# A change to a kernel

A Trainium2 kernel in Tile. Each change is traced through the code before it is run; then its result is given, and at the end why.

## The inputs

From the reference program:

~~~python
D_MODEL = 2048
BATCH = 1
SEQ = 512
DEPTH = 1
HEAD_DIM = 128
N_HEADS_A = D_MODEL // 256
N_KV_A = max(1, N_HEADS_A // 4)
N_HEADS_B = D_MODEL // 256
GRID_W = 64
NA_ROWS = 8
NA_COLS = 16
Q_BLOCK = 128
ROPE_THETA = 10000.0
ROPE_AXIS_DIM = HEAD_DIM // 2
D_FF = -(-(8 * D_MODEL) // (3 * 256)) * 256
NORM_EPS = 1e-6
IN_SPLITS = (
    N_HEADS_A * HEAD_DIM,
    N_KV_A * HEAD_DIM,
    N_KV_A * HEAD_DIM,
    N_HEADS_B * HEAD_DIM,
    N_HEADS_B * HEAD_DIM,
    N_HEADS_B * HEAD_DIM,
    D_MODEL,
    D_MODEL,
)
D_IN = sum(IN_SPLITS)
kernel_name = "hybrid_gqa_natten_gated_encoder_block"
_drawn_inputs = setup_inputs
def setup_inputs(seed: int = 0) -> dict:
    key = jax.random.key(seed)
    ks = jax.random.split(key, 20)
    f32 = jnp.float32
    D = D_MODEL
    def w(k, shape, fan_in):
        return jax.random.normal(k, shape, f32) * (fan_in ** -0.5)
    def gain(k, shape):
        return 1.0 + 0.05 * jax.random.normal(k, shape, f32)
    return {
        "x": jax.random.normal(ks[0], (BATCH, SEQ, D), f32),
        "c": jax.random.normal(ks[1], (BATCH, D), f32),
        "w_ada": w(ks[2], (DEPTH, D, 6 * D), D) * 0.5,
        "b_ada": 0.02 * jax.random.normal(ks[3], (DEPTH, 6 * D), f32),
        "norm1_w": gain(ks[4], (DEPTH, D)),
        "w_in": w(ks[5], (DEPTH, D, D_IN), D),
        "q_norm_w": gain(ks[6], (DEPTH, HEAD_DIM)),
        "k_norm_w": gain(ks[7], (DEPTH, HEAD_DIM)),
        "nat_rpb": 0.1 * jax.random.normal(ks[8], (DEPTH, N_HEADS_B, 2 * NA_ROWS - 1, 2 * NA_COLS - 1), f32),
        "w_oa": w(ks[9], (DEPTH, N_HEADS_A * HEAD_DIM, D), N_HEADS_A * HEAD_DIM),
        "w_ob": w(ks[10], (DEPTH, N_HEADS_B * HEAD_DIM, D), N_HEADS_B * HEAD_DIM),
        "w_out": w(ks[11], (DEPTH, D, D), D),
        "norm2_w": gain(ks[12], (DEPTH, D)),
        "w_ffn_gate": w(ks[13], (DEPTH, D, D_FF), D),
        "w_ffn_up": w(ks[14], (DEPTH, D, D_FF), D),
        "w_ffn_down": w(ks[15], (DEPTH, D_FF, D), D_FF),
        "final_w": gain(ks[16], (D,)),
    }
def setup_inputs(seed=0):
    import zlib
    import numpy as np
    out = dict(_drawn_inputs(seed))
    spreads = {}
    factors = {'b_ada': 3.074,
     'norm1_w': 8.0,
     'q_norm_w': 8.0,
     'k_norm_w': 8.0,
     'nat_rpb': 8.0,
     'norm2_w': 3.782}
    for name, (base, spread) in spreads.items():
        noise = np.random.default_rng([zlib.crc32(name.encode()), seed]).standard_normal(out[name].shape)
        drawn = base * np.exp(spread * noise) if base else spread * noise
        out[name] = __import__('jax').numpy.asarray(drawn.astype(out[name].dtype))
    for name, factor in factors.items():
        out[name] = (out[name] * factor).astype(out[name].dtype)
    return out
~~~

## The kernel

This version passes the check below. Parts that the changes do not touch are left out, as marked.

~~~python
import functools
import itertools
from contextlib import ExitStack
import numpy as np
import concourse.bass as bass
import concourse.tile as tile
from concourse import mybir
from concourse._compat import with_exitstack
from concourse.masks import make_identity
F32 = mybir.dt.float32
F32R = mybir.dt.float32r
AF = mybir.ActivationFunctionType
ALU = mybir.AluOpType
AX = mybir.AxisListType
P = 128
D = 2048
T = 512
NT = T // P
KT = D // P
HD = 128
GRID_W = 64
ROWS = T // GRID_W
WIN = 16
HALF = WIN // 2
DFF = 5632
FT = DFF // P
EPS = 1e-6
SCALE = HD ** -0.5
NEG = -1.0e30
QA, KA, VA, QB, KB, VB, GA, GB = 0, 1024, 1280, 1536, 2560, 3584, 4608, 6656
RPB_R, RPB_C = 2 * ROWS - 1, 2 * WIN - 1
TB_PAD = 240
TB_LEN = 945
TB_RUN = 720
def token_order(a):
    n, d = a.shape
    return np.ascontiguousarray(a.reshape(ROWS, GRID_W, d).transpose(1, 0, 2)).reshape(n, d)
def grid_order(a):
    n, d = a.shape
    return np.ascontiguousarray(a.reshape(GRID_W, ROWS, d).transpose(1, 0, 2)).reshape(n, d)
def rope_tables():
    t = np.arange(T)
    row = (t // GRID_W).astype(np.float32)
    col = (t % GRID_W).astype(np.float32)
    ax = HD // 2
    inv = (np.float32(10000.0) ** (-np.arange(0, ax, 2, dtype=np.float32) / np.float32(ax))).astype(np.float32)
    ang = np.concatenate([row[:, None] * inv[None], col[:, None] * inv[None]], axis=-1).astype(np.float32)
    cos = np.repeat(np.cos(ang).astype(np.float32), 2, axis=1)
    sin = np.repeat(np.sin(ang).astype(np.float32), 2, axis=1)
    sin[:, 0::2] *= -1.0
    both = np.concatenate([token_order(cos), token_order(sin)], axis=1)
    return np.ascontiguousarray(both.reshape(NT, P, 2 * HD).transpose(1, 0, 2)).reshape(P, NT * 2 * HD)
def window_masks():
    def block(i, b0, b1):
        m = np.full((P, (b1 - b0) * P), NEG, np.float32)
        for p in range(P):
            col = i * WIN + p // ROWS
            cs = min(max(col - HALF, 0), GRID_W - WIN)
            for kc in range((i + b0) * WIN, (i + b1) * WIN):
                if cs <= kc < cs + WIN:
                    o = (kc - (i + b0) * WIN) * ROWS
                    m[p, o:o + ROWS] = 0.0
        return m
    return np.concatenate([block(1, -1, 2), block(0, 0, 2), block(NT - 1, -1, 1)], axis=1)
@with_exitstack
def encoder_block(ctx: ExitStack, tc, xp, c, w_mod, w_gmod, b_ada, norm1_w, w_in, q_norm_w, k_norm_w, tb,
                  w_oa, w_ob, w_out, norm2_w, w_gate, w_up, w_down, final_w, rope, wmask, out):
    nc = tc.nc
    V, S, G = nc.vector, nc.scalar, nc.gpsimd
    const = ctx.enter_context(tc.tile_pool(name="const", bufs=1))
    small = ctx.enter_context(tc.tile_pool(name="small", bufs=4))
    ps = ctx.enter_context(tc.tile_pool(name="ps", bufs=1, space=bass.MemoryType.PSUM))
    edge = ctx.enter_context(tc.tile_pool(name="edge", bufs=1, side="right"))
    edge.tile([P, 56], F32, name="edge")
    wp = tc.alloc_tile_pool(name="wp", bufs=3, side="right")
    io = tc.alloc_tile_pool(name="io", bufs=3, side="right")
    wbufs = {"raw": 4, "w": 3, "pad": 0, "at": 0}
    def wtile(tag):
        at = wbufs["at"]
        return wp.tile([P, 1024 + wbufs["pad"]], F32R, tag=tag, name=tag, bufs=wbufs["w"])[:, at:at + 1024]
    dram = ctx.enter_context(tc.tile_pool(name="dram", bufs=1, space=bass.MemoryType.DRAM))
    def bank(tag):
        return ps.tile([P, 512], F32, tag=tag, name=tag, bufs={"mm": 4, "S": 2, "T": 1, "Y": 1}[tag])
    const.tile([P, 88], F32, name="left_edge")
    ident = const.tile([P, P], F32, name="ident")
    make_identity(nc, ident)
    ones = const.tile([P, P], F32, name="ones")
    V.memset(ones, 1.0)
    ones_r = const.tile([P, P], F32R, name="ones_r")
    V.tensor_copy(ones_r, ones)
    def split(hi, lo, src, eng=V):
        ins = S.activation(hi, src, AF.Copy)
        if wbufs.get("pin"):
            tc.keep_in_program_order(ins)
        eng.tensor_sub(lo, src, hi)
    def pair(pool, tag, width, bufs):
        return (pool.tile([P, width], F32R, tag=tag + "h", name=tag + "h", bufs=bufs),
                pool.tile([P, width], F32R, tag=tag + "l", name=tag + "l", bufs=bufs))
    def mm3(o, lh, ll, rh, rl, start, stop, **kw):
        nc.tensor.matmul(o, lh, rh, start=start, stop=False, **kw)
        nc.tensor.matmul(o, lh, rl, start=False, stop=False, **kw)
        nc.tensor.matmul(o, ll, rh, start=False, stop=stop, **kw)
    def unit(w, k0, nk, c0, ncol, buf=()):
        pool, tag, bufs = buf or (wp, "raw", wbufs["raw"])
        raw = pool.tile([P, 1024], F32, tag=tag, name=tag, bufs=bufs)
        r3 = raw[:, :nk * ncol].rearrange("p (k n) -> p k n", k=nk)
        nc.sync.dma_start(r3, w[k0 * P:(k0 + nk) * P, c0:c0 + ncol].rearrange("(k p) n -> p k n", p=P))
        return raw[:, :nk * ncol], r3
    def wsplit(w, k0, nk, c0, ncol, eng=V):
        raw, _ = unit(w, k0, nk, c0, ncol)
        hi, lo = wtile("whi"), wtile("wlo")
        split(hi[:, :nk * ncol], lo[:, :nk * ncol], raw, eng)
        v = lambda t: t[:, :nk * ncol].rearrange("p (k n) -> p k n", k=nk)
        return v(hi), v(lo)
    bg = []
    later = []
    between = []
    def step():
        if between:
            (between.pop(0) or (lambda: None))()
    def pump():
        while later:
            later.pop(0)()
        if bg:
            try:
                next(bg[0])
            except StopIteration:
                bg.pop(0)
                pump()
    def form1(ws, c0, g, xs, banks, evac, eng=V):
        nk = 8 // g
        n = len(xs)
        for k0 in range(0, n, nk):
# ... lines 134 to 143 left out
        for wi, bs in enumerate(banks):
            for j in range(g):
                evac(wi, j, bs[j])
    def form2(w, c0, xs, evac, r0=0, eng=V, tiles=range(NT), tags=("mm",) * NT):
        n = len(xs)
        banks = {i: bank(t) for i, t in zip(tiles, tags)}
        for k0 in range(0, n, 2):
# ... lines 151 to 161 left out
    def rsqrt_mean(ssq, n, width):
        ms = small.tile([P, 24], F32, tag="ms", name="ms")[:, :width]
        r = small.tile([P, 24], F32, tag="rr", name="rr")[:, :width]
        t = small.tile([P, 24], F32, tag="rt", name="rt")[:, :width]
        V.tensor_scalar(ms, ssq, 1.0 / n, EPS, op0=ALU.mult, op1=ALU.add)
        S.activation(t, ms, AF.Sqrt)
        V.reciprocal(r, t)
        V.tensor_mul(t, r, r)
        V.tensor_mul(t, t, ms)
        V.tensor_scalar(t, t, -0.5, 1.5, op0=ALU.mult, op1=ALU.add)
        V.tensor_mul(r, r, t)
        return r
    def square(src, acc):
        junk = io.tile([P, 512], F32, tag="io", name="junk")
        S.activation(junk, src, AF.Square, accum_out=acc)
    def row_rstd(acc):
        ssq = small.tile([P, 1], F32, tag="ssq", name="ssq")
        V.reduce_sum(ssq, acc, axis=AX.X)
        return rsqrt_mean(ssq, D, 1)
    p_h = tc.alloc_tile_pool(name="p_h", bufs=1, side="left")
    p_cb = tc.alloc_tile_pool(name="p_cb", bufs=1, side="left")
    cb = p_cb.tile([P, D], F32, name="cb")
    p_q = tc.alloc_tile_pool(name="p_q", bufs=1, side="left")
    p_x = tc.alloc_tile_pool(name="p_x", bufs=1, side="right")
    vrow = io.tile([P, 512], F32, tag="io", name="vrow")[:112, :P]
    row = lambda ap: ap.rearrange("o (k p) -> (o k) p", p=P)
    crow = p_x.tile([1, D], F32, name="crow")
    nc.scalar.dma_start(crow, c)
    nc.scalar.dma_start(vrow[0:16], row(c))
    nc.scalar.dma_start(vrow[16:32], row(norm1_w))
    nc.scalar.dma_start(vrow[32:48], row(norm2_w))
    nc.scalar.dma_start(vrow[48:80], row(b_ada[:, 0:2 * D]))
    nc.scalar.dma_start(vrow[80:112], row(b_ada[:, 3 * D:5 * D]))
    vps = bank("Y")
    nc.tensor.transpose(vps[:, :112], vrow, ident[:112, :112])
    vec = const.tile([P, 112], F32, name="vec")
    V.tensor_copy(vec, vps[:, :112])
    cact = const.tile([P, KT], F32, name="cact")
    S.activation(cact, vec[:, 0:16], AF.Silu)
    n1, n2 = vec[:, 16:32], vec[:, 32:48]
    b_sh1, b_sc1, b_sh2, b_sc2 = (vec[:, 48 + 16 * i:64 + 16 * i] for i in range(4))
    s1 = const.tile([P, KT], F32, name="s1")
    t1 = const.tile([P, KT], F32, name="t1")
    s2 = const.tile([P, KT], F32, name="s2")
    t2 = const.tile([P, KT], F32, name="t2")
    for b_s in (b_sc1, b_sc2):
        V.tensor_scalar(b_s, b_s, 1.0, None, op0=ALU.add)
    abuf = []
    def gate_sums(g, q, acc):
        G.memset(acc, 0.0)
        col = (2 + 3 * g) * D + q * 512
        nc.sync.dma_start(acc[0:1, :], b_ada[:, col:col + 512])
        for k0 in range(0, KT, 2):
            _, r3 = unit(w_gmod, k0, 2, g * D + q * 512, 512, abuf)
            for e in range(2):
                tc.keep_in_program_order(V.scalar_tensor_tensor(
                    acc, r3[:, e], cact[:, k0 + e:k0 + e + 1], acc, op0=ALU.mult, op1=ALU.add))
            yield
    def gate_row(dst, q, acc, tag):
        hi, lo = (io.tile([P, 512], F32R, tag="io", name="ada_s") for _ in range(2))
        split(hi, lo, acc)
        y = bank(tag)
        nc.tensor.matmul(y, ones_r, hi, start=True, stop=False)
        nc.tensor.matmul(y, ones_r, lo, start=False, stop=True)
        o = io.tile([P, 512], F32, tag="io", name="ada_o")
        S.activation(o[0:1, :], y[0:1, :], AF.Copy)
        nc.sync.dma_start(dst[q], o[0:1, :])
    def gate1(q):
        acc = io.tile([P, 512], F32, tag="acc", name="acc", bufs=2)
        yield from gate_sums(0, q, acc)
        yield
        yield
        gate_row(g1_d, q, acc, "Y")
        yield
    def c_rows(cb, crow):
        for q in range(4):
            b = bank("S")
            nc.tensor.matmul(b, ones[0:1, :], crow[:, q * 512:(q + 1) * 512], start=True, stop=True)
            S.activation(cb[:, q * 512:(q + 1) * 512], b, AF.Silu)
    def ada_mod(m, k, cb, to, pool, tag, bufs):
        s, b_s, nw, t, b_t = to
        y = small.tile([P, 2, 2], F32, tag="mod", name="mod")
        for j in range(2):
            r0 = (2 * m + 1 - j) * D + k * P
            for e in range(2):
                es = slice(e * 1024, (e + 1) * 1024)
                raw = pool.tile([P, 1024], F32, tag=tag, name="araw", bufs=bufs)
                nc.sync.dma_start(raw, w_mod[r0:r0 + P, es])
                tc.keep_in_program_order(V.scalar_tensor_tensor(
                    raw, raw, 1.0, cb[:, es], op0=ALU.mult, op1=ALU.mult, accum_out=y[:, e, j:j + 1]))
                if j == 0 or e == 0:
                    yield
        with tc.high_priority():
            z = small.tile([P, 2], F32, tag="modz", name="modz")
            V.tensor_add(z, y[:, 0], y[:, 1])
            V.scalar_tensor_tensor(s[:, k:k + 1], z[:, 0:1], b_s[:, k:k + 1], nw[:, k:k + 1], op0=ALU.add, op1=ALU.mult)
            V.tensor_add(t[:, k:k + 1], z[:, 1:2], b_t[:, k:k + 1])
        yield
    def rows(dst, src):
        for q in range(4):
            nc.sync.dma_start(dst[:, q * 512:(q + 1) * 512], src[q].partition_broadcast(P).rearrange("p o d -> p (o d)"))
    st = lambda dt: p_q.tile([P, 512], dt, tag="st", name="st", bufs=2 * NT)
    q_acc = [st(F32) for _ in range(NT)]
    rp = p_q.tile([P, NT, 2, HD], F32, name="rp")
    xplace = {(i, q): f"h{8 + 2 * q + i // 2}{'hl'[i % 2]}" for i in range(NT) for q in range(3)}
    xt = [[p_h.tile([P, 512], F32, tag=xplace[i, q], name=f"xt{i}{q}") if q < 3 else
           p_x.tile([P, 512], F32, name=f"xt{i}{q}") for q in range(4)] for i in range(NT)]
    c_rows(cb, crow)
    ssq4 = small.tile([P, NT], F32, tag="ssq4", name="ssq4", bufs=1)
    mv = small.tile([P, NT, 2], F32, tag="mv", name="mv", bufs=1)
    sq = small.tile([P, NT, 2], F32, tag="sq", name="sq", bufs=1)
    for i in range(NT):
        bn = small.tile([P, 2, 6], F32, tag="bn", name="bn")
        for q in (2, 0, 3, 1):
            nc.sync.dma_start(xt[i][q], xp[i * P:(i + 1) * P, q * 512:(q + 1) * 512])
            if q < 2:
                square(xt[i][q], sq[:, i, q:q + 1])
            else:
                V.bn_stats(bn[:, q - 2], xt[i][q])
        V.bn_aggr(mv[:, i], bn)
    V.tensor_mul(ssq4, mv[:, :, 0], mv[:, :, 0])
    V.tensor_add(ssq4, ssq4, mv[:, :, 1])
    V.scalar_tensor_tensor(ssq4, ssq4, 1024.0, sq[:, :, 0], op0=ALU.mult, op1=ALU.add)
    V.tensor_add(ssq4, ssq4, sq[:, :, 1])
    r4 = rsqrt_mean(ssq4, D, NT)
    def scale_x(q):
        for i in range(NT):
            if q == 0 or i % 2:
                S.activation(xt[i][q], xt[i][q], AF.Copy, scale=r4[:, i:i + 1])
            else:
                V.tensor_scalar(xt[i][q], xt[i][q], r4[:, i:i + 1], None, op0=ALU.mult)
    scale_x(0)
    hT = []
    sg_a = [dram.tile([P, T], F32, name=f"sga{j}") for j in range(KT)]
    sg_b = [dram.tile([P, T], F32, name=f"sgb{j}") for j in range(KT)]
    keep = {GA + 512 * n: sg_a[4 * n:4 * n + 4] for n in range(4)}
    accs = {QA: q_acc} | {c0: [p_x.tile([P, T], F32, name=f"acc{c0}_{j}") for j in range(4)] for c0 in keep}
    EARLY, MID, LATE = (0, 1, 2, 4, 8, 12, 16), (0, 2, 4, 8, 12, 16), (0, 4, 8, 12, 16)
    kv_b = [bank("mm") for _ in range(NT)]
    turn = itertools.cycle("SST")
    def ada1(k):
        for _ in ada_mod(0, k, cb, (s1, b_sc1, n1, t1, b_sh1), p_x, "araw", 4):
            pass
    def h_tile(k):
        with tc.high_priority():
            tp = bank("Y")
            for i in range(NT):
                nc.tensor.transpose(tp[:, i * P:(i + 1) * P], xt[i][k // 4][:, k % 4 * P:(k % 4 + 1) * P], ident)
            hf = io.tile([P, T], F32, tag="io", name="hf")
            S.activation(hf, tp, AF.Identity, scale=s1[:, k:k + 1], bias=t1[:, k:k + 1])
            hT.append(pair(p_h, f"h{k}", T, 1))
            split(*hT[k], hf)
    kv = []
    for k in range(KT):
        if k % 2 == 0:
            whi, wlo = wsplit(w_in, k, 2, KA, 512)
        if k == 0:
            ada1(0)
        if k % 4 == 1 and k < 13:
            scale_x(k // 4 + 1)
        h_tile(k)
        if k == 0:
            ada1(1)
        for i in range(NT):
            sl = slice(i * P, (i + 1) * P)
            mm3(kv_b[i], hT[k][0][:, sl], hT[k][1][:, sl], whi[:, k % 2], wlo[:, k % 2], k == 0, k == KT - 1)
# ... lines 328 to 331 left out
        for c0, acc in accs.items():
            ends = {QA: EARLY, GA: MID}.get(c0, LATE)
            if k + 1 not in ends:
                continue
            a0 = ends[ends.index(k + 1) - 1]
            ws = {}
            for k0 in range(a0, k + 1, 2):
                m = min(2, k + 1 - k0)
                hi, lo = wsplit(w_in, k0, m, c0, 512)
                ws.update({k0 + e: (hi[:, e], lo[:, e]) for e in range(m)})
            for i in range(4):
                sl = slice(i * P, (i + 1) * P)
                b = bank(next(turn))
                for kk in range(a0, k + 1):
                    (wh, wl), (hh, hl) = ws[kk], hT[kk]
                    if c0 == QA:
                        mm3(b, hh[:, sl], hl[:, sl], wh, wl, kk == a0, kk == k)
                    else:
                        mm3(b, wh[:, sl], wl[:, sl], hh, hl, kk == a0, kk == k)
                if a0 == 0:
                    S.activation(acc[i], b, AF.Copy)
                else:
                    V.tensor_add(acc[i], acc[i], b)
                if k == KT - 1 and c0 in keep:
                    nc.sync.dma_start(keep[c0][i], acc[i])
        if k + 2 < KT:
            ada1(k + 2)
    p_x.release()
    def keep_gate(dst):
        def evac(w, j, b):
            o = io.tile([P, T], F32, tag="go", name="go", bufs=2)
            V.tensor_copy(o, b)
            nc.sync.dma_start(dst[j], o)
        return evac
    def gates(dst, base, j0, j1, eng=V):
        for j in range(j0, j1, 2):
            form1([w_in], base + j * P, 2, hT, [[bank("mm"), bank("mm")]], keep_gate(dst[j:]), eng)
    p_a = tc.alloc_tile_pool(name="p_a", bufs=1, side="right")
    nc.sync.dma_start(rp, rope.rearrange("p (i s d) -> p i s d", i=NT, s=2))
    nw = {}
    for nm, w in (("q", q_norm_w), ("k", k_norm_w)):
        nw[nm] = p_q.tile([P, HD], F32, name=f"nw{nm}")
        nc.sync.dma_start(nw[nm], w.partition_broadcast(P).rearrange("p o d -> p (o d)"))
    def head_ssq(src, nh, acc):
        for h in range(nh):
            junk = io.tile([P, 512], F32, tag="io", name="junk")[:, :HD]
            S.activation(junk, src[:, h * HD:(h + 1) * HD], AF.Square, accum_out=acc[:, h:h + 1])
    def norm_rope(src, nh, i, r, w, dst):
# ... lines 380 to 382 left out
        a, b, rot = (p_a.tile([P, 512], F32, tag="rt", name="rt", bufs=3) for _ in range(3))
# ... lines 384 to 390 left out
        tp = bank("T")
        for h in range(nh):
            nc.tensor.transpose(tp[:, h * P:(h + 1) * P], a[:, h * HD:(h + 1) * HD], ident)
        hi, lo = (d.rearrange("p (h t) -> p h t", h=nh)[:, :, i * P:(i + 1) * P] for d in dst)
        split(hi, lo, h3(tp))
    kT = pair(p_a, "k", 2 * T, 1)
    def rstds(srcs, nh):
        ssq = small.tile([P, 16], F32, tag="ssq16", name="ssq16")[:, :NT * nh]
        for i, src in enumerate(srcs):
            head_ssq(src, nh, ssq[:, nh * i:nh * i + nh])
        r = rsqrt_mean(ssq, HD, NT * nh)
        return [r[:, nh * i:nh * i + nh] for i in range(NT)]
# ... lines 403 to 409 left out
    q1 = [p_a.tile([P, 512], F32, tag="q1", name="q1", bufs=NT) for _ in range(NT)]
# ... lines 411 to 417 left out
    y_d = [dram.tile([P, T], F32, name=f"y{h}") for h in range(16)]
    def keep_y(h, yb):
        o = io.tile([P, T], F32, tag="y", name="yo", bufs=2)
        S.activation(o, yb, AF.Copy)
        nc.scalar.dma_start(y_d[h], o)
    def softmax(pool, src, scale, w, bufs=2):
        mx = small.tile([P, 1], F32, tag="mx", name="mx")
        V.reduce_max(mx, src, axis=AX.X)
        V.tensor_scalar(mx, mx, -scale, None, op0=ALU.mult)
        e = pool.tile([P, 512], F32, tag="e", name="e", bufs=bufs)[:, :w]
        sm = small.tile([P, 1], F32, tag="sm", name="sm")
        S.activation(e, src, AF.Exp, bias=mx, scale=scale, accum_out=sm)
        rs = small.tile([P, 1], F32, tag="rs", name="rs")
# ... lines 431 to 469 left out
    g1_d = [dram.tile([1, 512], F32, name=f"g1d{q}") for q in range(4)]
    g2_d = [dram.tile([1, 512], F32, name=f"g2d{q}") for q in range(4)]
    p_ar = tc.alloc_tile_pool(name="p_ar", bufs=1, side="right")
# ... lines 473 to 476 left out
    p_b = tc.alloc_tile_pool(name="p_b", bufs=1, side="right")
    msk = p_b.tile([P, 7 * P], F32, name="msk")
    nc.sync.dma_start(msk, wmask)
    KR = [(0, 2), (0, 3), (1, 4), (2, 4)]
    MS = [3 * P, 0, 0, 5 * P]
    def bias_of(h):
        raw = p_b.tile([P, 768], F32, tag="braw", name="braw", bufs=1)[:, :TB_RUN]
# ... lines 484 to 486 left out
        bm = p_b.tile([P, 7 * P], F32, tag="bm", name="bm", bufs=2)
# ... lines 488 to 494 left out
    def att_b(h, q, k, v, vs):
        bm = bias_of(h)
        pt = [t.rearrange("p (k q) -> p k q", k=NT) for t in pair(p_b, "pt", NT * T, 1)]
        for i in range(NT):
# ... lines 499 to 504 left out
            s = p_b.tile([P, 384], F32, tag="sb", name="sb", bufs=2)[:, :w]
# ... lines 506 to 513 left out
        for n, kk in enumerate((1, 2, 0, 3)):
# ... lines 515 to 531 left out
    p_y = tc.alloc_tile_pool(name="p_y", bufs=1, side="right")
    yT = [pair(p_y, f"y{k}", T, 1) for k in range(KT)]
    for h in range(KT):
        yr = p_y.tile([P, T], F32, tag="yr", name="yr", bufs=2)
# ... lines 536 to 540 left out
    gpool = tc.alloc_tile_pool(name="gpool", bufs=1, side="left")
    gate = gpool.tile([P, D], F32, name="gate1")
    p_m = tc.alloc_tile_pool(name="p_m", bufs=1, side="left")
    mT = [pair(p_m, f"m{k}", T, 1) for k in range(KT)]
    def gated(src, dst):
        def evac(w, j, b):
            g = io.tile([P, T], F32, tag="io", name="g")
            nc.sync.dma_start(g, src[j])
            S.activation(g, g, AF.Sigmoid)
            o = p_y.tile([P, T], F32, tag="o", name="o", bufs=4)
            V.tensor_mul(o, g, b)
            dst.append(o)
        return evac
# ... lines 554 to 560 left out
    x2_d = dram.tile([P, NT, D], F32, name="x2d")
    sqp = [small.tile([P, 2, 4], F32, tag=f"sq{n}", name=f"sq{n}", bufs=1) for n in range(2)]
    sq2 = [sqp[i // 2][:, i % 2] for i in range(NT)]
    x2, n3, p_r, p_z = [], [], None, None
    def switch():
# ... lines 566 to 573 left out
        wp = tc.alloc_tile_pool(name="wf", bufs=1, side="right", reuse_waits="tile")
        io = tc.alloc_tile_pool(name="io2", bufs=3, side="right", reuse_waits="tile")
        wbufs.update(raw=5, w=5, pad=64)
        p_z = tc.alloc_tile_pool(name="p_z", bufs=1, side="right", reuse_waits="tile")
        p_r = tc.alloc_tile_pool(name="p_r", bufs=1, side="right", reuse_waits="tile")
        x2.extend(p_r.tile([P, D], F32, tag=f"x{i}", name=f"x{i}") for i in range(NT))
        n3.extend(p_r.tile([P, 512], F32, tag=f"n{i}", name=f"n{i}") for i in range(NT))
    def load_x():
        rows(gate, g1_d)
        for i in range(NT):
            nc.sync.dma_start(x2[i], xp[i * P:(i + 1) * P, :])
    between.extend((None, switch))
    between.extend((load_x,))
    def residual(cc, g, ssq, eng, keep=None):
        cs = slice(cc * 512, (cc + 1) * 512)
        def evac(i, b):
            o = io.tile([P, 512], F32, tag="io", name="ro")
            V.tensor_mul(o, b, g[:, cs])
            eng.tensor_add(x2[i][:, cs], x2[i][:, cs], o)
            if ssq:
                square(x2[i][:, cs], ssq[i][:, cc:cc + 1])
            if keep is not None:
                nc.sync.dma_start(keep[:, i, cs], x2[i][:, cs])
        return evac
    OTHER = ("S", "S", "T", "Y")
    for cc in range(3):
        form2(w_out, cc * 512, mT, residual(cc, gate, sq2, G, x2_d), tags=OTHER if cc % 2 else ("mm",) * NT)
    ORDER = (1, 2, 3, 5, 6, 7, 4)
    HALVES = ((1,), (2, 3), (5, 6), (7, 4)), ((1,), (2, 4), (5, 6), (7, 3))
    BANK = {1: "mm", 2: "mm", 3: "mm", 5: "mm", 6: "S", 7: "S", 4: "Y"}
    def form_pool(name, side):
        return tc.alloc_tile_pool(name=name, bufs=1, side=side, reuse_waits="tile")
    def half(t, n=2):
        return t.rearrange("p (a q n) -> p a q n", q=2, n=256) if n == 2 else t.rearrange("p (q n) -> p q n", q=2)
    def split7(parts, tiles, kinds):
        d = {}
        for (src, views), (hi, lo), rs in zip(parts, tiles, kinds):
            split(hi, lo, src)
            for r, v in zip(rs, views):
                d[r] = (v(hi), v(lo))
        return d
    def wforms(w, k0, c0):
# ... lines 616 to 619 left out
        (_, b11, b12), (r1, b21, b22) = rt
        ta = wp.tile([P, 1024], F32, tag="ta", name="ta", bufs=2)
        tb = wp.tile([P, 1024], F32, tag="tb", name="tb", bufs=1)
        t1, t2_ = (half(ta)[:, a] for a in range(2))
# ... lines 624 to 628 left out
        hl = [[wtile(t) for t in ("whi", "wlo")] for _ in range(4)]
# ... lines 630 to 634 left out
    def group7(wsrc, xs, order, dst):
# ... lines 636 to 648 left out
        with tc.high_priority():
            p1 = io.tile([P, 512], F32, tag="io", name="p1").rearrange("p (c n) -> p c n", c=2)
# ... lines 651 to 658 left out
    SU = KT // 4
    FU = FT // 4
    def raw_tile(name):
        return wp.tile([P, 1024], F32, tag="raw", name=name, bufs=wbufs["raw"])
    turn = itertools.cycle("SST")
    blk = lambda t: t.rearrange("p (q n) -> p q n", q=2)
    hx = {s: {} for s in range(SU)}
    eo = {}
    def h2_half(s, t, e, tiles):
        eo[s, t] = e
        for a in range(2):
# ... lines 670 to 682 left out
        for a, r, (hi, lo) in zip(range(2), ((1, 2), ("21", 4))[t], tiles):
            split(hi, lo, e[:, a * 512:(a + 1) * 512])
            hx[s][r] = (blk(hi), blk(lo))
    def normed(n):
        ssq = small.tile([P, 2], F32, tag="ssq2", name="ssq2")
        V.reduce_sum(ssq, sqp[n], axis=AX.X)
        r = rsqrt_mean(ssq, D, 2)
        for c0, c1 in ((0, 512), (512, 1536), (1536, D)):
# ... lines 691 to 698 left out
    def two(pool, tag):
        return [pool.tile([P, 512], F32R, tag=tag + t, name=tag + t) for t in "hl"]
    def last_group(pr):
        form2(w_out, 3 * 512, mT, lambda i, b: residual(3, gate, sq2, V if i % 2 else G, x2_d)(i, b), tiles=pr,
              tags=("mm", "mm") if pr[0] else ("S", "S"))
        normed(pr[0] // 2)
    def early(s):
        e = p_z.tile([P, 1024], F32, tag="ze", name="ze") if s == 0 else raw_tile("eo")
        h2_half(s, 0, e, [two(p_z, f"z{s}{a}") for a in range(2)])
    last_group((0, 1))
    wu = {}
    def w_units(s):
        wbufs["at"] = 16
        for e in range(2):
            wu[s, e] = wsplit(w_gate, 4 * s + 2 * e, 2, 0, 512)
# ... lines 714 to 719 left out
    xt2 = {(s, n): [f_a.tile([P, 1024], F32R, tag=f"x{s}{n}{t}", name=f"x{s}{n}{t}") for t in "hl"]
           for s in range(SU - 1) for n in (2, 3) if (s, n) != (2, 3)}
    def s_forms(s):
        e0, e1 = eo.pop((s, 0)), eo.pop((s, 1))
        a11, a12, a21, a22 = e0[:, :512], e0[:, 512:], e1[:, :512], e1[:, 512:]
        sa = wp.tile([P, 1024], F32, tag="ta", name="sa", bufs=2)
        sb = wp.tile([P, 1024], F32, tag="tb", name="sb", bufs=1)
# ... lines 727 to 730 left out
        for n, src, rs in ((2, sa, (5, 6)), (3, sb, (7, 3))):
            if (s, n) not in xt2:
                xt2[s, n] = [(f_a if s < SU - 1 else fb[0]).tile([P, 1024], F32R, tag=f"x{s}{n}{t}", name=f"x{s}{n}{t}")
# ... lines 734 to 739 left out
    def classical(s, t, part=(0, 1)):
        for f2 in part:
            for e in range(2):
                hi, lo = wu[s, e]
                xh, xl = hx[s][((1, 2), ("21", 4))[t][e]]
                for q in range(2):
                    for f in (2 * f2, 2 * f2 + 1):
                        fs = slice(f * P, (f + 1) * P)
                        first, last = (s, e, q, t) == (0, 0, 0, 0), (s, e, q) == (SU - 1, 1, 1)
                        mm3(banks[f][:, t * 256:(t + 1) * 256], hi[:, q, fs], lo[:, q, fs], xh[:, q], xl[:, q],
                            first, last, skip_group_check=True)
    def p21(s):
        if s < 2:
            t = f_a.tile([P, 1024], F32R, tag=f"x23{'hl'[s]}", name=f"p21{s}")
            return t[:, :512], t[:, 512:]
        at, wbufs["at"] = wbufs["at"], 0
        t = [wtile(t)[:, :512] for t in ("whi", "wlo")]
        wbufs["at"] = at
        return t
    def second(s):
        b = two(f_a, f"x{s}b") if s < SU - 1 else fb[1]
        h2_half(s, 1, raw_tile("eo"), [p21(s), b])
    def both(s):
        h2_half(s, 0, raw_tile("eo"), [two(f_a, f"x{s}{a}") for a in range(2)])
        if s == SU - 1:
            t = p_z.tile([P, 1024], F32R, tag="ze", name="z3")
            fb[1] = t[:, :512], t[:, 512:]
        second(s)
# ... lines 768 to 789 left out
    ff_d = [dram.tile([P, 2048], F32, name=f"ffd{n}") for n in range(FU)]
    c_p = form_pool("c", "right")
    def c_tile():
        c = c_p.tile([P, 2048], F32, tag="c", name="c", bufs=3)
        return c, c.rearrange("p (a t q n) -> p a t q n", a=2, t=2, q=2)
    pair0 = []
    def first_pair(s):
        if s == SU - 1:
            wbufs["at"] = 0
            raw = raw_tile("ffr")
            nc.sync.dma_start(raw, ff_d[0][:, :1024])
            pair0.extend((wtile("whi"), wtile("wlo")))
            split(*pair0, raw)
    def gated_out(n, cs):
        for a in range(2):
            sl = slice(a * 1024, (a + 1) * 1024)
            V.tensor_mul(cs[1][:, sl], cs[1][:, sl], cs[0][:, sl])
        nc.sync.dma_start(ff_d[n], cs[1])
# ... lines 808 to 831 left out
    def end_gate():
# ... lines 833 to 838 left out
        x2 = [p_c.tile([P, D], F32, name=f"xr{i}") for i in range(NT)]
        g2 = p_c.tile([P, D], F32, name="g2")
        p_fl = form_pool("p_fl", "left")
        abuf[:] = [wp, "ta", 2]
        acc = wp.tile([P, 1024], F32, tag="tb", name="acc2", bufs=1)
# ... lines 844 to 846 left out
    def gate2(q):
        gate_row(g2_d, q, acc2[q], "mm")
        nc.sync.dma_start(g2[:, q * 512:(q + 1) * 512], g2_d[q].partition_broadcast(P).rearrange("p o d -> p (o d)"))
    def merge(c, i):
        cs = slice(c * 1024, (c + 1) * 1024)
        t = wp.tile([P, 1024], F32, tag="ta", name="xs", bufs=2)
        nc.sync.dma_start(t, x2_d[:, i, cs])
        V.tensor_mul(x2[i][:, cs], x2[i][:, cs], g2[:, cs])
        V.tensor_add(x2[i][:, cs], x2[i][:, cs], t)
    class Tokens:
        def __init__(self, t):
            self.t = t
        def __getitem__(self, ix):
            t, c = divmod(ix[1].start // P, 2)
            return self.t[:, t, c * P:(c + 1) * P]
    class FF:
        def __init__(self, u0, n):
            self.u0, self.n, self.pairs = u0, n, {}
        def __len__(self):
            return 4 * self.n
        def pair(self, j):
            if j not in self.pairs and j == self.u0 == 0:
                self.pairs[0] = pair0
            if j not in self.pairs:
                n, a = divmod(j, 2)
                raw = raw_tile("ffr")
                nc.sync.dma_start(raw, ff_d[self.u0 + n][:, a * 1024:(a + 1) * 1024])
                pool, tag = (p_f, f"f{j}") if j < 9 and self.n > 1 else (p_fl, f"l{j}")
                hl = [pool.tile([P, 1024], F32R, tag=tag + t, name=tag + t) for t in "hl"]
                split(*hl, raw)
                self.pairs[j] = hl
            return self.pairs[j]
        def __getitem__(self, k):
            j, q = divmod(k, 2)
            return tuple(Tokens(half(t)[:, :, q]) for t in self.pair(j))
    f0 = 40
    wl = {}
    fw = []
    def last_w(j):
        cc, k = divmod(j, 2)
        raw, _ = unit(w_down, f0 + 2 * k, 2, cc * 512, 512)
        wl[cc, k] = [p_f.tile([P, 1024], F32R, tag=f"f{j}{t}", name=f"lw{j}{t}") for t in "hl"]
        split(*wl[cc, k], raw)
    def load_fw():
        for j, t in enumerate("hl"):
            w = p_f.tile([P, 1024], F32, tag=f"f8{t}", name=f"fw{j}")
            nc.sync.dma_start(w, final_w[j * 1024:(j + 1) * 1024].partition_broadcast(P))
            fw.append(w)
    def pin(on):
        wbufs["pin"] = on
    chunks = [FF(0, 5), FF(5, 5), FF(10, 1)]
# ... lines 898 to 915 left out
    sq3 = [small.tile([P, 4], F32, tag=f"sq3{i}", name=f"sq3{i}", bufs=1) for i in range(NT)]
    for i in range(NT):
        sl = slice(i * P, (i + 1) * P)
# ... lines 919 to 941 left out
def kernel(x, c, w_ada, b_ada, norm1_w, w_in, q_norm_w, k_norm_w, nat_rpb, w_oa, w_ob, w_out, norm2_w,
# ... lines 943 to 948 left out
    tb = np.zeros((nh, ROWS, TB_LEN), nat_rpb.dtype)
    for r in range(ROWS):
        tb[:, r, TB_PAD - 7 + r:TB_PAD - 7 + r + RPB_R * RPB_C] = flat
    tb = tb.reshape(nh * ROWS, TB_LEN)
    sh1, sc1, gm1, sh2, sc2, gm2 = np.split(np.asarray(w_ada[0]), 6, axis=1)
    arrays = {
        "xp": token_order(np.asarray(x)[0]), "c": f(c), "w_mod": f(np.concatenate([m.T for m in (sh1, sc1, sh2, sc2)])), "w_gmod": f(np.concatenate([gm1, gm2], axis=1)),
        "b_ada": f(b_ada),
        "norm1_w": f(norm1_w), "w_in": f(w_in[0]), "q_norm_w": f(q_norm_w), "k_norm_w": f(k_norm_w), "tb": tb,
        "w_oa": f(w_oa[0]), "w_ob": f(w_ob[0]), "w_out": f(w_out[0]), "norm2_w": f(norm2_w),
# ... lines 959 to 962 left out
    aps = {n: nc.dram_tensor(f"in_{n}", a.shape, mybir.dt.from_np(a.dtype), kind="ExternalInput").ap()
           for n, a in arrays.items()}
    out = nc.dram_tensor("out_0", (T, D), F32, kind="ExternalOutput").ap()
# ... lines 966 to 970 left out
~~~

## The check

Each version is built for the chip and then run in the instruction-level simulator with its race detector on. The run must end, and the outputs must be finite and agree with the reference within bounds. A version can fail by a data race, a semaphore race, a deadlock, NaN or inf, wrong values, a read of memory that it has not written, or a refusal by the build. The simulator fills memory that was never written with NaN and refuses most reads of bytes that still belong to an earlier tile. Tile gives a tile its slot at its first write; tiles of one tag take their slots in the order in which the code first writes them, while other ready work may be reordered; a deadlock over slots is found when the kernel is built.

## Change 1, to the kernel above

~~~diff
--- before.py
+++ after.py
@@ -63,8 +63,8 @@
         return m
     return np.concatenate([block(1, -1, 2), block(0, 0, 2), block(NT - 1, -1, 1)], axis=1)
 @with_exitstack
-def encoder_block(ctx: ExitStack, tc, xp, c, w_mod, w_gmod, b_ada, norm1_w, w_in, q_norm_w, k_norm_w, tb,
-                  w_oa, w_ob, w_out, norm2_w, w_gate, w_up, w_down, final_w, rope, wmask, out):
+def encoder_block(ctx: ExitStack, tc, xp, c, vrows, w_mod, w_gmod, b_ada, w_in, q_norm_w, k_norm_w, tb,
+                  w_oa, w_ob, w_out, w_gate, w_up, w_down, final_w, rope, wmask, out):
     nc = tc.nc
     V, S, G = nc.vector, nc.scalar, nc.gpsimd
     const = ctx.enter_context(tc.tile_pool(name="const", bufs=1))
@@ -112,6 +112,8 @@
         split(hi[:, :nk * ncol], lo[:, :nk * ncol], raw, eng)
         v = lambda t: t[:, :nk * ncol].rearrange("p (k n) -> p k n", k=nk)
         return v(hi), v(lo)
+    def raw_tile(name):
+        return wp.tile([P, 1024], F32, tag="raw", name=name, bufs=wbufs["raw"])
     bg = []
     later = []
     between = []
@@ -159,12 +161,14 @@
             pump()
         for i in tiles:
             evac(i, banks[i])
-    def rsqrt_mean(ssq, n, width):
+    def rsqrt_mean(ssq, n, width, beside=None):
         ms = small.tile([P, 24], F32, tag="ms", name="ms")[:, :width]
         r = small.tile([P, 24], F32, tag="rr", name="rr")[:, :width]
         t = small.tile([P, 24], F32, tag="rt", name="rt")[:, :width]
         V.tensor_scalar(ms, ssq, 1.0 / n, EPS, op0=ALU.mult, op1=ALU.add)
         S.activation(t, ms, AF.Sqrt)
+        if beside:
+            beside()
         V.reciprocal(r, t)
         V.tensor_mul(t, r, r)
         V.tensor_mul(t, t, ms)
@@ -173,7 +177,7 @@
         return r
     def square(src, acc):
         junk = io.tile([P, 512], F32, tag="io", name="junk")
-        S.activation(junk, src, AF.Square, accum_out=acc)
+        return S.activation(junk, src, AF.Square, accum_out=acc)
     def row_rstd(acc):
         ssq = small.tile([P, 1], F32, tag="ssq", name="ssq")
         V.reduce_sum(ssq, acc, axis=AX.X)
@@ -183,21 +187,34 @@
     cb = p_cb.tile([P, D], F32, name="cb")
     p_q = tc.alloc_tile_pool(name="p_q", bufs=1, side="left")
     p_x = tc.alloc_tile_pool(name="p_x", bufs=1, side="right")
+    pin = tc.keep_in_program_order
+    st = lambda dt: p_q.tile([P, 512], dt, tag="st", name="st", bufs=2 * NT)
+    q_acc = [st(F32) for _ in range(NT)]
+    rp = p_q.tile([P, NT, 2, HD], F32, name="rp")
+    def h_pair(k, dt=F32R):
+        return p_h.tile([P, 1024], dt, tag=f"h{k}", name=f"h{k}" if dt == F32R else f"xt{k}")
+    xt = [[h_pair(8 + i, F32), p_x.tile([P, 1024], F32, name=f"xu{i}")] for i in range(NT)]
+    x_of = lambda i, q: xt[i][q // 2][:, q % 2 * 512:(q % 2 + 1) * 512]
+    for i in range(NT):
+        for e in (1, 0):
+            pin(nc.sync.dma_start(xt[i][e], xp[i * P:(i + 1) * P, e * 1024:(e + 1) * 1024]))
     vrow = io.tile([P, 512], F32, tag="io", name="vrow")[:112, :P]
-    row = lambda ap: ap.rearrange("o (k p) -> (o k) p", p=P)
-    crow = p_x.tile([1, D], F32, name="crow")
-    nc.scalar.dma_start(crow, c)
-    nc.scalar.dma_start(vrow[0:16], row(c))
-    nc.scalar.dma_start(vrow[16:32], row(norm1_w))
-    nc.scalar.dma_start(vrow[32:48], row(norm2_w))
-    nc.scalar.dma_start(vrow[48:80], row(b_ada[:, 0:2 * D]))
-    nc.scalar.dma_start(vrow[80:112], row(b_ada[:, 3 * D:5 * D]))
+    nc.scalar.dma_start(cb[0:1, :], c)
+    nc.scalar.dma_start(vrow, vrows)
+    warm = small.tile([P, 2], F32, tag="ssq", name="warm")
+    pin(S.activation(warm[:, 0:1], ones[:, 0:1], AF.Silu))
+    for q in range(4):
+        b = bank("mm")
+        qs = slice(q * 512, (q + 1) * 512)
+        nc.tensor.matmul(b, ones[0:1, :], cb[0:1, qs], start=True, stop=True)
+        pin(S.activation(cb[:, qs], b, AF.Silu))
     vps = bank("Y")
-    nc.tensor.transpose(vps[:, :112], vrow, ident[:112, :112])
+    pin(nc.tensor.transpose(vps[:, :112], vrow, ident[:112, :112]))
     vec = const.tile([P, 112], F32, name="vec")
     V.tensor_copy(vec, vps[:, :112])
     cact = const.tile([P, KT], F32, name="cact")
-    S.activation(cact, vec[:, 0:16], AF.Silu)
+    pin(S.activation(cact, vec[:, 0:16], AF.Silu))
+    pin(S.activation(warm[:, 1:2], ones[:, 0:1], AF.Sqrt))
     n1, n2 = vec[:, 16:32], vec[:, 32:48]
     b_sh1, b_sc1, b_sh2, b_sc2 = (vec[:, 48 + 16 * i:64 + 16 * i] for i in range(4))
     s1 = const.tile([P, KT], F32, name="s1")
@@ -233,12 +250,7 @@
         yield
         gate_row(g1_d, q, acc, "Y")
         yield
-    def c_rows(cb, crow):
-        for q in range(4):
-            b = bank("S")
-            nc.tensor.matmul(b, ones[0:1, :], crow[:, q * 512:(q + 1) * 512], start=True, stop=True)
-            S.activation(cb[:, q * 512:(q + 1) * 512], b, AF.Silu)
-    def ada_mod(m, k, cb, to, pool, tag, bufs):
+    def ada_mod(m, k, cb, to, pool, tag, bufs, mine=lambda ins: ins):
         s, b_s, nw, t, b_t = to
         y = small.tile([P, 2, 2], F32, tag="mod", name="mod")
         for j in range(2):
@@ -246,7 +258,7 @@
             for e in range(2):
                 es = slice(e * 1024, (e + 1) * 1024)
                 raw = pool.tile([P, 1024], F32, tag=tag, name="araw", bufs=bufs)
-                nc.sync.dma_start(raw, w_mod[r0:r0 + P, es])
+                mine(nc.sync.dma_start(raw, w_mod[r0:r0 + P, es]))
                 tc.keep_in_program_order(V.scalar_tensor_tensor(
                     raw, raw, 1.0, cb[:, es], op0=ALU.mult, op1=ALU.mult, accum_out=y[:, e, j:j + 1]))
                 if j == 0 or e == 0:
@@ -260,102 +272,145 @@
     def rows(dst, src):
         for q in range(4):
             nc.sync.dma_start(dst[:, q * 512:(q + 1) * 512], src[q].partition_broadcast(P).rearrange("p o d -> p (o d)"))
-    st = lambda dt: p_q.tile([P, 512], dt, tag="st", name="st", bufs=2 * NT)
-    q_acc = [st(F32) for _ in range(NT)]
-    rp = p_q.tile([P, NT, 2, HD], F32, name="rp")
-    xplace = {(i, q): f"h{8 + 2 * q + i // 2}{'hl'[i % 2]}" for i in range(NT) for q in range(3)}
-    xt = [[p_h.tile([P, 512], F32, tag=xplace[i, q], name=f"xt{i}{q}") if q < 3 else
-           p_x.tile([P, 512], F32, name=f"xt{i}{q}") for q in range(4)] for i in range(NT)]
-    c_rows(cb, crow)
     ssq4 = small.tile([P, NT], F32, tag="ssq4", name="ssq4", bufs=1)
-    mv = small.tile([P, NT, 2], F32, tag="mv", name="mv", bufs=1)
-    sq = small.tile([P, NT, 2], F32, tag="sq", name="sq", bufs=1)
+    mv = small.tile([P, NT - 1, 2], F32, tag="mv", name="mv", bufs=1)
+    sq = small.tile([P, NT + 1], F32, tag="sq", name="sq", bufs=1)
+    def square2(i, e, acc):
+        pin(S.activation(rp.rearrange("p i s d -> p (i s d)"), xt[i][e], AF.Square, accum_out=acc))
     for i in range(NT):
-        bn = small.tile([P, 2, 6], F32, tag="bn", name="bn")
-        for q in (2, 0, 3, 1):
-            nc.sync.dma_start(xt[i][q], xp[i * P:(i + 1) * P, q * 512:(q + 1) * 512])
-            if q < 2:
-                square(xt[i][q], sq[:, i, q:q + 1])
-            else:
-                V.bn_stats(bn[:, q - 2], xt[i][q])
-        V.bn_aggr(mv[:, i], bn)
-    V.tensor_mul(ssq4, mv[:, :, 0], mv[:, :, 0])
-    V.tensor_add(ssq4, ssq4, mv[:, :, 1])
-    V.scalar_tensor_tensor(ssq4, ssq4, 1024.0, sq[:, :, 0], op0=ALU.mult, op1=ALU.add)
-    V.tensor_add(ssq4, ssq4, sq[:, :, 1])
-    r4 = rsqrt_mean(ssq4, D, NT)
+        if i < NT - 1:
+            bn = small.tile([P, 2, 6], F32, tag="bn", name="bn")
+            for q in range(2):
+                pin(V.bn_stats(bn[:, q], x_of(i, 2 + q)))
+            V.bn_aggr(mv[:, i], bn)
+        else:
+            V.tensor_mul(ssq4[:, :i], mv[:, :, 0], mv[:, :, 0])
+            V.tensor_add(ssq4[:, :i], ssq4[:, :i], mv[:, :, 1])
+            square2(i, 1, ssq4[:, i:i + 1])
+        square2(i, 0, sq[:, i:i + 1])
+    V.scalar_tensor_tensor(ssq4[:, :NT - 1], ssq4[:, :NT - 1], 1024.0, sq[:, :NT - 1], op0=ALU.mult, op1=ALU.add)
+    V.tensor_add(ssq4[:, NT - 1:], ssq4[:, NT - 1:], sq[:, NT - 1:NT])
+    mods = itertools.chain.from_iterable(
+        ada_mod(0, k, cb, (s1, b_sc1, n1, t1, b_sh1), p_x, "araw", 4, pin if k == 0 else lambda ins: ins)
+        for k in range(KT))
+    def ada1(n):
+        for _ in range(n):
+            next(mods, None)
+    r4 = rsqrt_mean(ssq4, D, NT, lambda: ada1(1))
     def scale_x(q):
         for i in range(NT):
+            x, r = x_of(i, q), r4[:, i:i + 1]
             if q == 0 or i % 2:
-                S.activation(xt[i][q], xt[i][q], AF.Copy, scale=r4[:, i:i + 1])
+                pin(S.activation(x, x, AF.Copy, scale=r))
             else:
-                V.tensor_scalar(xt[i][q], xt[i][q], r4[:, i:i + 1], None, op0=ALU.mult)
+                pin(V.tensor_scalar(x, x, r, None, op0=ALU.mult))
     scale_x(0)
+    ada1(3)
     hT = []
     sg_a = [dram.tile([P, T], F32, name=f"sga{j}") for j in range(KT)]
     sg_b = [dram.tile([P, T], F32, name=f"sgb{j}") for j in range(KT)]
     keep = {GA + 512 * n: sg_a[4 * n:4 * n + 4] for n in range(4)}
     accs = {QA: q_acc} | {c0: [p_x.tile([P, T], F32, name=f"acc{c0}_{j}") for j in range(4)] for c0 in keep}
-    EARLY, MID, LATE = (0, 1, 2, 4, 8, 12, 16), (0, 2, 4, 8, 12, 16), (0, 4, 8, 12, 16)
     kv_b = [bank("mm") for _ in range(NT)]
     turn = itertools.cycle("SST")
-    def ada1(k):
-        for _ in ada_mod(0, k, cb, (s1, b_sc1, n1, t1, b_sh1), p_x, "araw", 4):
-            pass
     def h_tile(k):
-        with tc.high_priority():
-            tp = bank("Y")
-            for i in range(NT):
-                nc.tensor.transpose(tp[:, i * P:(i + 1) * P], xt[i][k // 4][:, k % 4 * P:(k % 4 + 1) * P], ident)
-            hf = io.tile([P, T], F32, tag="io", name="hf")
-            S.activation(hf, tp, AF.Identity, scale=s1[:, k:k + 1], bias=t1[:, k:k + 1])
-            hT.append(pair(p_h, f"h{k}", T, 1))
-            split(*hT[k], hf)
-    kv = []
-    for k in range(KT):
-        if k % 2 == 0:
-            whi, wlo = wsplit(w_in, k, 2, KA, 512)
-        if k == 0:
-            ada1(0)
-        if k % 4 == 1 and k < 13:
-            scale_x(k // 4 + 1)
-        h_tile(k)
-        if k == 0:
-            ada1(1)
+        tp = bank("Y")
+        for i in range(NT):
+            pin(nc.tensor.transpose(tp[:, i * P:(i + 1) * P], x_of(i, k // 4)[:, k % 4 * P:(k % 4 + 1) * P], ident))
+        h = h_pair(k)
+        hT.append((h[:, :T], h[:, T:]))
+        at = dict(scale=s1[:, k:k + 1], bias=t1[:, k:k + 1])
+        S.activation(h[:, :T], tp, AF.Identity, **at)
+        hf = io.tile([P, T], F32, tag="io", name="hf")
+        S.activation(hf, tp, AF.Identity, **at)
+        V.tensor_sub(h[:, T:], hf, h[:, :T])
+    kv, wkv = [], {}
+    def kv_w(k, n):
+        hi, lo = wsplit(w_in, k, n, KA, 512)
+        wkv.update({k + e: (hi[:, e], lo[:, e]) for e in range(n)})
+    def kv_mm(k):
         for i in range(NT):
             sl = slice(i * P, (i + 1) * P)
-            mm3(kv_b[i], hT[k][0][:, sl], hT[k][1][:, sl], whi[:, k % 2], wlo[:, k % 2], k == 0, k == KT - 1)
+            mm3(kv_b[i], hT[k][0][:, sl], hT[k][1][:, sl], *wkv[k], k == 0, k == KT - 1)
         if k == KT - 1:
             for i in range(NT):
                 kv.append(st(F32))
                 S.activation(kv[i], kv_b[i], AF.Copy)
-        for c0, acc in accs.items():
-            ends = {QA: EARLY, GA: MID}.get(c0, LATE)
-            if k + 1 not in ends:
-                continue
-            a0 = ends[ends.index(k + 1) - 1]
-            ws = {}
-            for k0 in range(a0, k + 1, 2):
-                m = min(2, k + 1 - k0)
-                hi, lo = wsplit(w_in, k0, m, c0, 512)
-                ws.update({k0 + e: (hi[:, e], lo[:, e]) for e in range(m)})
-            for i in range(4):
-                sl = slice(i * P, (i + 1) * P)
-                b = bank(next(turn))
-                for kk in range(a0, k + 1):
-                    (wh, wl), (hh, hl) = ws[kk], hT[kk]
-                    if c0 == QA:
-                        mm3(b, hh[:, sl], hl[:, sl], wh, wl, kk == a0, kk == k)
+    def block(c0, b, i, ws, ks, a0, k):
+        sl = slice(i * P, (i + 1) * P)
+        for kk in ks:
+            (wh, wl), (hh, hl) = ws[kk], hT[kk]
+            if c0 == QA:
+                mm3(b, hh[:, sl], hl[:, sl], wh, wl, kk == a0, kk == k)
+            else:
+                mm3(b, wh[:, sl], wl[:, sl], hh, hl, kk == a0, kk == k)
+    def group_w(c0, a0, k):
+        ws = {}
+        for k0 in range(a0, k + 1, 2):
+            m = min(2, k + 1 - k0)
+            hi, lo = wsplit(w_in, k0, m, c0, 512)
+            ws.update({k0 + e: (hi[:, e], lo[:, e]) for e in range(m)})
+        return ws
+    kq = raw_tile("kq")
+    pin(nc.sync.dma_start(kq.rearrange("p (e n) -> p e n", e=2),
+                          w_in[0:P, 0:2 * KA].rearrange("p (e n) -> p e n", e=2)[:, :, 0:512]))
+    kqw = [wtile(t) for t in ("whi", "wlo")]
+    split(*kqw, kq)
+    wq, wkv[0] = ([t[:, e * 512:(e + 1) * 512] for t in kqw] for e in range(2))
+    h_tile(0)
+    A, B = (QA, GA), (GA + 512, GA + 1024, GA + 1536)
+    stages = (
+        ((0,), ((A, 0, 0),), {2: 1, 4: 1, 6: 1, 7: 1}, {5: 1}),
+        ((1,), ((B, 0, 1),), {n: 1 for n in range(2, 12)}, {7: 2, 11: 3}),
+        ((2,), ((A, 1, 2),), {n: 1 for n in (1, 3, 5, 7)}, {4: 4}),
+        ((3,), ((B, 2, 3),), {n: 1 for n in (1, 3, 5, 7, 9, 11)}, {4: 5, 11: 6}),
+        ((4, 5), ((A, 3, 5),), {n: 1 for n in (1, 2, 4, 5, 6, 8)}, {7: 7}),
+        ((6, 7), ((B, 4, 7),), {n: 1 for n in range(1, 13)}, {4: 8, 9: 9}),
+        ((8, 9), ((A, 6, 9),), {n: 1 for n in range(1, 9)}, {3: 10, 7: 11}),
+        ((10, 11), ((B, 8, 11),), {n: 1 for n in range(1, 11)}, {4: 12, 9: 13}),
+        ((12, 13), ((A, 10, 13),), {}, {2: 14, 5: 15}),
+        ((14, 15), ((A, 14, 15), (B, 12, 15)), {}, {}),
+    )
+    scales = {(1, 1): 1, (3, 12): 2, (6, 4): 3}
+    for m, (ks, work, sums, tiles) in enumerate(stages):
+        ahead = []
+        if m == 1:
+            c0, a0, k = B[0], 0, 1
+            ws = group_w(c0, a0, k)
+            for i in range(3):
+                ahead.append(bank(next(turn)))
+                block(c0, ahead[i], i, ws, (0,), a0, k)
+        for k in ks:
+            if k % 2:
+                kv_w(k, min(2, KT - k))
+            kv_mm(k)
+        n = 0
+        for groups, a0, k in work:
+            for c0 in groups:
+                if m == 0:
+                    ws = {0: wq} if c0 == QA else group_w(c0, a0, k)
+                elif not (ahead and n == 0):
+                    ws = group_w(c0, a0, k)
+                for i in range(4):
+                    if n < len(ahead):
+                        b = ahead[n]
+                        block(c0, b, i, ws, (1,), a0, k)
                     else:
-                        mm3(b, wh[:, sl], wl[:, sl], hh, hl, kk == a0, kk == k)
-                if a0 == 0:
-                    S.activation(acc[i], b, AF.Copy)
-                else:
-                    V.tensor_add(acc[i], acc[i], b)
-                if k == KT - 1 and c0 in keep:
-                    nc.sync.dma_start(keep[c0][i], acc[i])
-        if k + 2 < KT:
-            ada1(k + 2)
+                        b = bank(next(turn))
+                        block(c0, b, i, ws, range(a0, k + 1), a0, k)
+                    acc = accs[c0][i]
+                    if a0 == 0:
+                        pin(S.activation(acc, b, AF.Copy))
+                    else:
+                        V.tensor_add(acc, acc, b)
+                    if k == KT - 1 and c0 in keep:
+                        nc.sync.dma_start(keep[c0][i], acc)
+                    n += 1
+                    ada1(sums.get(n, 0))
+                    if (m, n) in scales:
+                        scale_x(scales[m, n])
+                    if n in tiles:
+                        h_tile(tiles[n])
     p_x.release()
     def keep_gate(dst):
         def evac(w, j, b):
@@ -658,8 +713,6 @@
             V.tensor_sub(d21, d21, p[4])
     SU = KT // 4
     FU = FT // 4
-    def raw_tile(name):
-        return wp.tile([P, 1024], F32, tag="raw", name=name, bufs=wbufs["raw"])
     turn = itertools.cycle("SST")
     blk = lambda t: t.rearrange("p (q n) -> p q n", q=2)
     hx = {s: {} for s in range(SU)}
@@ -951,11 +1004,13 @@
         tb[:, r, TB_PAD - 7 + r:TB_PAD - 7 + r + RPB_R * RPB_C] = flat
     tb = tb.reshape(nh * ROWS, TB_LEN)
     sh1, sc1, gm1, sh2, sc2, gm2 = np.split(np.asarray(w_ada[0]), 6, axis=1)
+    b = np.asarray(b_ada)
+    vrows = np.concatenate([np.asarray(a).reshape(-1, P) for a in (c, norm1_w, norm2_w, b[:, 0:2 * D], b[:, 3 * D:5 * D])])
     arrays = {
-        "xp": token_order(np.asarray(x)[0]), "c": f(c), "w_mod": f(np.concatenate([m.T for m in (sh1, sc1, sh2, sc2)])), "w_gmod": f(np.concatenate([gm1, gm2], axis=1)),
+        "xp": token_order(np.asarray(x)[0]), "c": f(c), "vrows": vrows, "w_mod": f(np.concatenate([m.T for m in (sh1, sc1, sh2, sc2)])), "w_gmod": f(np.concatenate([gm1, gm2], axis=1)),
         "b_ada": f(b_ada),
-        "norm1_w": f(norm1_w), "w_in": f(w_in[0]), "q_norm_w": f(q_norm_w), "k_norm_w": f(k_norm_w), "tb": tb,
-        "w_oa": f(w_oa[0]), "w_ob": f(w_ob[0]), "w_out": f(w_out[0]), "norm2_w": f(norm2_w),
+        "w_in": f(w_in[0]), "q_norm_w": f(q_norm_w), "k_norm_w": f(k_norm_w), "tb": tb,
+        "w_oa": f(w_oa[0]), "w_ob": f(w_ob[0]), "w_out": f(w_out[0]),
         "w_gate": f(w_ffn_gate[0]), "w_up": f(w_ffn_up[0]), "w_down": f(w_ffn_down[0]), "final_w": f(final_w),
         "rope": rope_tables(), "wmask": window_masks(),
     }
~~~

### Trace

1. The hunks in order.
 - The signature swaps `norm1_w`, `norm2_w` for `vrows`. `raw_tile` moves up unchanged.
 - `rsqrt_mean` gains `beside`. `square` returns its instruction.
 - The opening now loads x into `h_pair(8 + i, F32)` (tags h8..h11) and `xu{i}`, uses `cb[0:1, :]` for the row of c, four "mm" banks, and a `warm` tile on tag "ssq".
 - `c_rows` goes, and `ada_mod` gains `mine`.
 - Statistics write junk to `rp`. `mods` chains the `ada_mod(0, k, ...)` generators of all k, and `ada1(n)` advances them n yields.
 - `h_tile` drops `split` and writes `h` in halves.
 - The k loop becomes `stages`, with `sums`, `tiles`, `scales`, `ahead` and the joined first load `kq`.
 - The host builds `vrows`.

2. Is `vrows` complete? Row counts are 16 + 16 + 16 + 32 + 32 = 112, and `vrow` is `[:112, :P]`. The order c, norm1, norm2, b[0:2D], b[3D:5D] matches `vec[:, 0:16]`, `n1`, `n2` and the four bias slices. It closes. The host `kernel` is partly left out, so how the names reach the arguments is not printed.

3. Row of c: the DMA writes `cb[0:1, :]`. `nc.tensor.matmul(b, ones[0:1, :], cb[0:1, qs], ...)` reads 512 columns of one partition and fills one bank. The Silu then overwrites `cb[:, qs]`. That write follows the matmul through `b`, and the four quarters are disjoint. It closes.

4. Statistics: `rp` has 4 x 2 x 128 = 1024 columns, equal to `xt[i][e]`. Rows 0..2 use `bn_stats` on columns 1024..2047 and give (mean² + var) x 1024 plus `sq[:, i]`. Row 3 squares both halves, and the sum is `ssq4[:, 3:4] + sq[:, 3:4]`. `mv` with three entries is enough. All of `ssq4` is written before `rsqrt_mean` reads it.

5. Places of x: `x_of(i, q)` reads `xt[i][q // 2]`. Tag h8 is reused at `h_tile(8)`. The readers of `xt[0][0]` are `scale_x(0)`, `scale_x(1)` and `h_tile(0..7)`, all earlier in program order. The p_x bytes were 8 KiB for the third-column tiles plus 8 KiB for `crow`; now they are 16 KiB for `xu`. No growth.

6. Does the late `def pin(on)` break the closures? `square2`, `scale_x` and `h_tile` run only before that definition, and `mine` is taken at the start of `mods`. Closed.

7. First weights: `w_in[0:P, 0:2 * KA]` viewed as (e n), cut to 512, gives columns 0..511 and 1024..1535. These are QA and KA. `wq` and `wkv[0]` take the two halves, which is right.

8. Weight slots ("whi" has 3). Stage 0 writes kqw and GA. Stage 1 writes B0 and then kv(1,2), which takes kqw's slot after `kv_mm(0)` and the QA group. B1 takes GA's slot, and B2 takes B0's. In stage 4, kv(5,6) stays live beside two tiles of A 3..5, three in all. In stage 5, `kv_mm(6)` releases it before `kv_w(7, 2)`. No cycle appears.

9. Banks: stage 0 uses eight turns, S S T S S T S S. `ahead` then takes T, S, S, which is exactly the one T and two S banks. `kv_b` is on "mm", so `kv_mm(1)` does not need them. The fourth block asks for T after `ahead[0]` has been evacuated. The chain starts at kk 0 and goes on with `(1,)` without start. It closes.

10. K coverage: A has 0, 1..2, 3..5, 6..9, 10..13, 14..15. B has 0..1, 2..3, 4..7, 8..11, 12..15. Every index occurs once.

11. Who writes `s1[:, k:k + 1]` and `t1[:, k:k + 1]` before `h_tile(k)` reads them? `ada_mod` yields after (j,e) = (0,0), (0,1), (1,0), not after (1,1), and once more after writing s and t. So column k is written at advance 4(k + 1). `lambda: ada1(1)` makes 1, and `ada1(3)` makes 4. `h_tile(0)` needs 4, so it is served.

12. Stage 0 is `((0,), ((A, 0, 0),), {2: 1, 4: 1, 6: 1, 7: 1}, {5: 1})`.
 - n = 1: count 4. n = 2: count 5. n = 3: count 5. n = 4: count 6.
 - n = 5: `sums.get(5, 0)` is 0, so the count stays at 6. Then `h_tile(tiles[n])` calls `h_tile(1)`, which needs 8.
 - n = 6: count 7. n = 7: count 8, and only here are `s[:, 1:2]` and `t[:, 1:2]` written.

13. Is the count of 4 per column right? The later stages test it.
 - Stage 1 starts at 8. At n = 7 the count is 14, and tile 2 needs 12. At n = 11 it is 18, and tile 3 needs 16.
 - Stage 2 starts at 18. At n = 4 it is 20, and tile 4 needs exactly 20.
 - Stage 3 starts at 22. Tile 5 at n = 4 has 24 of 24, and tile 6 at n = 11 has 28 of 28.
 - Stage 4: tile 7 at n = 7 has 33 of 32. Stage 5: tile 8 has 38 of 36, and tile 9 has 43 of 40.
 - Stage 6 starts at 46: tile 10 has 49 of 44, and tile 11 has 53 of 48.
 - Stage 7 starts at 54: tile 12 has 58 of 52, tile 13 has 63 of 56, and the end count is 64. Tiles 14 and 15 are served.
 Only tile 1 is short, by two advances.

14. Can another line fill column 1 first? The printed lines write `s1` and `t1` only through `ada_mod`; the removed loop called `ada1(1)` after `h_tile(0)`, which finished column 1. Dependencies follow code order. The read in `S.activation(h[:, :T], tp, AF.Identity, **at)` comes before the write, so the later write at best waits behind it. No edge makes the read wait for the value. `high_priority` on the mod lines does not create one, and the preceding araw DMAs and sums of (1,0) and (1,1) are not traced at n = 5.

15. What does the read see? `s1` and `t1` are fresh tiles of `const`, with only column 0 written. Column 1 holds never-written bytes, which the simulator fills with NaN. The Trainium skill's ScalarE page gives func(scale * in + bias), so the operands are really consumed and `hT[1]` becomes NaN in both halves. That feeds `kv_mm(1)` and every projection.

16. `scale_x(1)` at (1,1) precedes `h_tile(4)`. `scale_x(2)` at (3,12) follows tile 6 and precedes `h_tile(8)`. `scale_x(3)` at (6,4) precedes `h_tile(12)`. All are served.

17. Forecast: space, banks, weight slots and operands give no refusal in the printed lines. The one fault is met early: `h_tile(1)` uses column 1 of `s1` and `t1` before any instruction writes it. The cause is a read of unwritten memory, with NaN as its consequence; the former should be reported first.

Verdict before the run: it reads memory that it has not written, or goes out of bounds (chance of passing: 4 in 100).

### Result

The version read memory that it had not written, or went out of bounds.

~~~text
RuntimeError: Attempt to read data for sbuf tensor t1_145 (id: 28) accessed memory that's uninitialized
~~~

## Trying a fix

Step 12 found this fault: `h_tile(1)` runs at count 6 of the 8 it needs. In the message, `t1_145` (id 28) is the bias tile `t1`, whose column 1 is unwritten. The tile belongs after the advance at n = 7.

~~~diff
--- before.py
+++ after.py
@@ -361,5 +361,5 @@
     A, B = (QA, GA), (GA + 512, GA + 1024, GA + 1536)
     stages = (
-        ((0,), ((A, 0, 0),), {2: 1, 4: 1, 6: 1, 7: 1}, {5: 1}),
+        ((0,), ((A, 0, 0),), {2: 1, 4: 1, 6: 1, 7: 1}, {7: 1}),
         ((1,), ((B, 0, 1),), {n: 1 for n in range(2, 12)}, {7: 2, 11: 3}),
         ((2,), ((A, 1, 2),), {n: 1 for n in (1, 3, 5, 7)}, {4: 4}),
~~~

At n = 7 `ada1` runs before the tile test, so the count is 8 and column 1 of `s1` and `t1` is written before `h_tile(1)`. Its first users, `kv_mm(1)` and the second steps of the B chains, come in stage 1. Later counts are unchanged, and no tile is added. The remaining risk is a second fault, hidden so far, in slot order or in left-out lines. Chance of passing: 89 in 100.

The patched version passed the check.

The run confirms that column 1 of both `s1` and `t1` is written in time and that the table's later counts hold together; the patched version was not run on a chip. The patch cures the order of write and read. It gives up making tile 1 at n = 5, two trips earlier. The printed table shows no other tile short.

## Why change 1 failed

The rule that decides the case comes from program order: a read that the code issues before a write cannot receive that write, because Tile derives its dependencies from that order. In the table, `ada1(sums.get(n, 0))` comes before `h_tile(tiles[n])` within one trip, so the last advance that a tile needs may stand at the tile's own n or earlier, but not at a later n.

Before the change, `ada1` ran a column's generator to its end, and `ada1(1)` stood ahead of the trip that called `h_tile(1)`. A chip would use leftover bytes as scale and bias, corrupting `hT[1]` (not run).

The trace in hindsight. The verdict before the run was right and by the real cause. Step 12 decided it, resting on the four advances per column of step 11. The later counts of step 13 also hold, including the exact fits at tiles 4, 5 and 6 (20, 24 and 28). The list in step 5 of the readers of `xt[0][0]` leaves out `square2(i, 0, sq[:, i:i + 1])` at i = 0, which also comes earlier in program order, so its conclusion stands. The failing run settles that `t1` was read unwritten; the NaN spread in step 15 was not reached. Step 2 left the mapping of the host arguments to unprinted lines, and the check of the patched version found no fault there.

To carry over. When a generator's work is spread over a schedule table, count its yields per item and compare the running total with the item each consumer reads, at every table entry, including the order of producer and consumer calls within one trip.
